# A change to a kernel

A Trainium2 kernel in raw Bass. Each change is traced through the code before it is run; then its result is given, and at the end why.

## The inputs

From the reference program:

~~~python
D_MODEL = 1024
BATCH = 1
SEQ = 256
DEPTH = 2
MIX_WIDTH = D_MODEL
SSD_HEADS = 8
SSD_HEAD_DIM = 64
SSD_INNER = SSD_HEADS * SSD_HEAD_DIM
SSD_GROUPS = 2
SSD_STATE = 128
SSD_CONV = 4
SSD_CHUNK = 256
SSD_XBC = SSD_INNER + 2 * SSD_GROUPS * SSD_STATE
SC_HEADS = 4
SC_HEAD_DIM = 64
SC_WIDTH = SC_HEADS * SC_HEAD_DIM
SC_CONV = 3
NSA_HEADS = 4
NSA_HEAD_DIM = 64
NSA_WIDTH = NSA_HEADS * NSA_HEAD_DIM
NSA_KV = NSA_HEAD_DIM
CMP_BLOCK = 32
CMP_STRIDE = 16
CMP_HIDDEN = 128
SEL_BLOCK = 64
SEL_TOPK = 16
SEL_LOCAL = 2
WINDOW = 512
Q_BLOCK = 128
ROPE_THETA = 10000.0
D_FF = 2752
FFN_CONV = 3
EPS = 1e-6
NEG = -1e30
FORCE = 1e9
IN_SIZES = (SSD_INNER, SSD_XBC, SSD_HEADS, SC_WIDTH, SC_WIDTH, SC_WIDTH, NSA_WIDTH,
            NSA_KV, NSA_KV, NSA_KV, NSA_KV, NSA_KV, NSA_KV, 3 * NSA_HEADS)
N_IN = sum(IN_SIZES)
GRID_W = 64
CTX_LEN = 256
N_MIXERS = 4
N_MOD = 9
D_FF_2 = 2816
ROPE_BASE = 10000.0
ROPE_DIM = 64
NEG_INF = -1e30
MLA_HEADS = 8
MLA_Q_RANK = 512
MLA_NOPE = 128
def setup_inputs(seed=0):
    out = dict(first_inputs(seed))
    for name, value in second_inputs(seed + 1).items():
        if name != "x":
            out[name + "_2"] = value
    return out
def setup_inputs(seed=0):
    import zlib
    import numpy as np
    out = dict(_drawn_inputs(seed))
    spreads = {}
    factors = {'ssd_d': 5.875,
     'ssd_norm_w': 3.509,
     'cmp_k_pos': 8.0,
     'cmp_v_pos': 8.0,
     'ffn_norm_w': 3.17,
     'ffn_conv_b': 3.16,
     'final_norm_w': 2.776,
     'mod_b_2': 2.872,
     'norm_g_2': 8.0,
     'final_norm_g_2': 2.802,
     'mla_q_norm_2': 8.0,
     'mla_kv_norm_2': 8.0,
     'swa_sink_2': 8.0}
    for name, (base, spread) in spreads.items():
        noise = np.random.default_rng([zlib.crc32(name.encode()), seed]).standard_normal(out[name].shape)
        drawn = base * np.exp(spread * noise) if base else spread * noise
        out[name] = jnp.asarray(drawn.astype(out[name].dtype))
    for name, factor in factors.items():
        out[name] = (out[name] * factor).astype(out[name].dtype)
    return out
~~~

## The kernel

This version passes the check below. Parts that the changes do not touch are left out, as marked.

~~~python
from contextlib import ExitStack
import concourse.bass as bass
import numpy as np
from concourse import mybir
F32 = mybir.dt.float32
F32R = mybir.dt.float32r
ALU = mybir.AluOpType
ACT = mybir.ActivationFunctionType
AXX = mybir.AxisListType.X
P = 128
DM = 1024
KD = DM // P
T = 256
# ... lines 14 to 22 left out
CMP_BLOCK, CMP_STRIDE, N_CMP = 32, 16, 15
# ... lines 24 to 41 left out
for _l in range(LAYERS):
    STAGES += [(f"l{_l}_in", 13, PANEL), (f"l{_l}_out", 4, PANEL), (f"l{_l}_up", FF1_TILES, PANEL),
# ... lines 44 to 47 left out
STAGES += ffn_stages("m0a") + [("mla_down", 4, PANEL), ("mla_o", 4, PANEL)] + ffn_stages("m0b") + ffn_stages("m1a")
STAGES += [("swa_qkv", 7, PANEL), ("swa_o", 4, PANEL), ("m1b_up", FF2_TILES, PANEL), ("m1b_down", 2 * KD, DOWN)]
# ... lines 50 to 55 stand in the diff
SPLIT_AT = {}
for _name, _count, _ in STAGES:
# ... lines 58 to 91 left out
for _k, (_name, _n, _) in enumerate(ORDER):
# ... lines 93 to 121 left out
class Chain:
    def __init__(self, eng, sem):
        self.eng, self.sem, self.n = eng, sem, 0
    def __call__(self, ins):
        self.n += 1
        ins.then_inc(self.sem, 1)
# ... lines 128 to 157 left out
def two_blocks(nc, xT, ctxT, params_d, consts_d, weights, out_d):
    ctx = ExitStack()
    with ctx:
# ... lines 161 to 169 left out
        def S(name):
            if name not in sems:
                sems[name] = ctx.enter_context(nc.semaphore(name))
            return sems[name]
# ... lines 174 to 177 left out
        H = bytes_at[0]
        bytes_at[0] += 32768
        h_wide = [sb(f"h_{n}", [P, KD, 2 * T], F32R, at=H + 16384 * i) for i, n in enumerate(("hi", "lo"))]
        h_thin = [sb(f"hx_{n}", [P, KD, T], F32R, at=H + 8192 * i) for i, n in enumerate(("hi", "lo"))]
# ... lines 182 to 188 left out
        sct = sb("sct", [P, 2, T], at=H + 26624)
# ... lines 190 to 202 left out
        eps = sb("eps", [P, 1])
        eps_squared = sb("eps_squared", [P, 1])
        first_gain = sb("first_gain", [P, KD])
        root_warm = sb("root_warm", [P, 1])
# ... lines 207 to 224 left out
        raw_end = [sb(f"raw_end_{n}", [P, RAW_W], F32R, at=A + 6144 + 2048 * i) for i, n in enumerate(("hi", "lo"))]
        cond_diag = sb("cond_diag", [P, 2, 512], at=A + 4096)
        cva = sb("cva", [P, 2, 2, T], at=H)
        raw_last = [sb(f"raw_last_{n}", [P, T], F32R, at=H + 4096 + 1024 * i) for i, n in enumerate(("hi", "lo"))]
        swS = sb("swS", [P, 2, 2, 512], at=A)
        swr = sb("swr", [P, 2, 2 * T], at=A)
        nPC = sb("nPC", [P, 2, 2, 16])
        hid_parts = sb("hid_parts", [P, P])
        pick = sb("pick", [P, 2, N_CMP])
# ... lines 234 to 238 left out
        hid = sb("hid", [P, 2, N_CMP])
        kc = sb("kc", [P, 2, N_CMP])
        vc = sb("vc", [N_CMP, 64])
        bank = [ctx.enter_context(nc.psum_tensor(f"bank{b}", [P, 512], F32)) for b in range(8)]
# ... lines 243 to 258 left out
        krq, at = region(at, 4, T)
# ... lines 260 to 266 left out
        for _ in range(2):
# ... lines 268 to 273 left out
        lat, _ = region(7 * 512 + 3840, 6, 512)
# ... lines 275 to 289 left out
        def h_of(N):
            return h_wide if N > T else h_thin
# ... lines 292 to 305 left out
            return bank[(0, 2, 3, 4, 5, 6, 0, 2)[m]]
# ... lines 307 to 312 stand in the diff
        def swa_unit(u):
            return u // 2, u % 2, slice(u % 2 * P, (u % 2 + 1) * P), halves
# ... lines 315 to 318 left out
        def _(sp):
# ... lines 320 to 322 left out
            for k, (name, n, width) in enumerate(ORDER):
# ... lines 324 to 340 left out
        def _(pool):
            for n in inv:
                nc.gpsimd.memset(inv[n][:, :], 1.0 / n).then_inc(S("fills"), 1)
            nc.gpsimd.memset(eps[:, :], EPS).then_inc(S("fills"), 1)
            nc.gpsimd.memset(eps_squared[:, :], EPS * EPS).then_inc(S("fills"), 1)
            squares_at, added = 0, 0
            for squares, adds, a, b in NORMS:
# ... lines 348 to 354 left out
                squares_at += squares
        @block.tensor
        def _(pe):
            tally = Tally()
            take = tally.take
            def mm(out, lhsT, rhs, start, stop):
                return nc.tensor.matmul(out, lhsT, rhs, start=start, stop=stop, skip_group_check=True)
# ... lines 362 to 387 left out
            def both(pair, *index):
                return tuple(x[index] for x in pair)
# ... lines 390 to 434 left out
            def stream_input(order):
                b = take("norm_split", 2 * KD)
                def ready(s, k=KD - 1):
                    pe.wait_ge(S("norm_split"), b + order.index(s) * KD + k + 1)
# ... lines 439 to 610 left out
            def mixers(l):
                L = f"l{l}"
                ready = split_input(T)
                h = h_thin
# ... lines 615 to 623 left out
                def in_steps(a, b):
                    for i in range(a, b):
                        j, t, k = i // 16, i // 8 % 2, i % 8
                        if t == k == 0:
                            held[0] = panel(L + "_in", IN_ORDER[j])
                            if j >= 3:
                                pe.wait_ge(S("in_evac"), e + (j if j > 9 else j - 1))
                        last = mm3(in_bank(j)[:, t * T:(t + 1) * T], cols(held[0], (t * KD + k) * P),
                                   both(h, slice(None), k), k == 0, k == KD - 1)
                        if t and k == KD - 1:
                            last.then_inc(S("panels_used"), 1)
                in_steps(16, 56)
                pe.wait_ge(S("consts_in"), 16)
                pe.wait_ge(S("in_evac"), e + 3)
                for i, t in enumerate((U_KCVC, U_KS, U_Q, U_Q + 1)):
                    last = mm(bank[2 + i // 2][:, (i % 2) * T:(i % 2 + 1) * T], con("rot"), U[:, t, PAD:UW], True, True)
                last.then_inc(S("rotated"), 1)
                in_steps(56, 72)
# ... lines 642 to 653 left out
                in_steps(72, 96)
# ... lines 655 to 658 left out
                for i in range(CMP_BLOCK // 2):
                    for c in range(2):
                        rows, at = 64 * c + 32 * (i % 2), (16 * c + i) * N_CMP
                        last = mm(bank[6][rows:rows + 32, 0:P], tpos[:, at:at + 32], ws[c][:, i * P:(i + 1) * P], i < 2, i >= 14)
                        if i == 15:
                            last.then_inc(S("raw_free"), 1)
                def spread_condition(i):
                    if l == 0:
                        pe.wait_ge(S("cond_diag"), 4 * i + 4)
# ... lines 668 to 673 stand in the diff
                   True, True).then_inc(S("hid_sum"), 1)
                in_steps(100, 108)
                pe.wait_ge(S("hid_ready"), l + 1)
                mm(bank[6][:, 160:160 + N_CMP], par(f"k_w2{l}"), hid[:, 0, :], True, True)
                mm(bank[6][0:N_CMP, 192:256], hid[:, 1, :], par(f"v_w2{l}"), True, True).then_inc(S("cmp_kv"), 1)
                spread_condition(0)
# ... lines 680 to 689 stand in the diff
                    for t in range(4):
                        last = nc.tensor.transpose(bank[4 + tb][:, t * P:(t + 1) * P], xc[:, t, tb * P:(tb + 1) * P], ident)
                    last.then_inc(S("x_turned"), 1)
                pe.wait_ge(S("xbc_ready"), x + 8)
                pe.wait_ge(S("kv_ready"), l + 1)
                for g in range(GROUPS):
                    if g and l == 0:
                        pe.wait_ge(S("cond_act"), 4)
                    B, C = xc[:, 4 + g, :], xc[:, 6 + g, :]
# ... lines 699 to 707 stand in the diff
                        last = mm(bank[2 + 2 * (t % 2) + h2][:, 0:T], one, acsT[at:at + HEADS, :], True, True)
                    last.then_inc(S("ssd_spread"), 1)
                def head_pair(t):
# ... lines 711 to 714 left out
                    for kb, to, at in ((0, slice(0, T), slice(0, T)), (1, slice(P, T), slice(T, 384))):
                        for h2, rows in enumerate(halves):
# ... lines 717 to 733 stand in the diff
                        pe.wait_ge(S("ssd_out"), d + 3 + u)
                    else:
                        pe.wait_ge(S("nsa_out"), n0 + u - 1)
                    if u:
                        pe.wait_ge(S("nsa_turned"), n0 + u)
                    else:
                        pe.wait_ge(S("ssd_gap"), d + 4)
                    for h2 in range(2):
                        pe.wait_ge(S("nsa_probs"), 2 * (n0 + u) + h2 + 1)
                        nc.tensor.transpose(bank[6 + u % 2][0:N_CMP, (1 + h2) * P:(2 + h2) * P], nPC[:, u % 2, h2, 0:N_CMP], ident)
                        for c in range(2 * b + 2):
                            last = nc.tensor.transpose(bank[4 + h2][:, c * P:(c + 1) * P],
                                                       nP[:, u % 2, h2, c * P:(c + 1) * P], ident)
                        last.then_inc(S("nsa_flips"), 1)
                def product(u):
                    _, b, _, _ = nsa_unit(u)
                    pe.wait_ge(S("nsa_turned"), n0 + u + 1)
                    o = bank[6 + u % 2]
                    for h2, rows in enumerate(halves):
                        mm(o[rows, 0:P], vc[:, :], nPCT[0:N_CMP, h2, :], True, False)
                    for c in range(2 * b + 2):
                        branch, kb = divmod(c, b + 1)
                        for h2, rows in enumerate(halves):
                            last = mm(o[rows, 0:P], tm[:, kb, 8 + 64 * branch:72 + 64 * branch],
                                      nPT[:, h2, c * P:(c + 1) * P], False, c == 2 * b + 1)
                    last.then_inc(S("nsa_prod"), 1)
                m = take("mixed", 8)
                r = take("res_done", KD)
                ws = {}
                def out_part(n, ks):
# ... lines 764 to 773 stand in the diff
                spread(1)
                in_steps(148, 152)
                head_pair(0)
                spread(2)
                in_steps(152, 156)
                head_pair(1)
# ... lines 780 to 820 stand in the diff
            mm(bank[7][:, 0:T], inv[1024][:, :], first_squares[:, 1, :], False, True).then_inc(S("norm_sum"), 1)
# ... lines 822 to 889 left out
            def pair_queries(p, scores=None):
# ... lines 891 to 893 left out
                for t in range(4, 7):
                    pair_tile(p, t, w, 4, (t - 4) * 512, 0).then_inc(S("pair_tile" if t < 6 else "panels_used"), 1)
                    if scores and t == 4:
                        scores()
            def pair_rot(p):
                _, qr, _, _, _ = pairs[p % 2]
                pe.wait_ge(S("pair_evac"), 7 * p + 7)
                mm(rot_bank(p)[:, 0:T], con("rot"), qr[:, 0:T], True, True).then_inc(S("pair_rot"), 1)
            def lat_scores(u):
                p, b, q, W = lat_unit(u)
                qn, qr, qrot, kn, _ = pairs[p % 2]
                if u:
                    pe.wait_ge(S("lat_max"), u)
# ... lines 907 to 916 left out
            def lat_flips(u):
                W = lat_unit(u)[3]
# ... lines 919 to 926 left out
            def lat_products(u):
                p, b, _, W = lat_unit(u)
# ... lines 929 to 964 left out
            def swa_scores(u):
                i, _, q, heads = swa_unit(u)
# ... lines 967 to 1033 left out
            def swa_products(u):
                i, _, _, heads = swa_unit(u)
# ... lines 1036 to 1056 left out
        def _(act):
            take = Tally().take
            def run(out, in_, func, **kw):
                return nc.scalar.activation(out, in_, func, **kw)
# ... lines 1061 to 1070 left out
            def entry_high(name, n, i):
# ... lines 1072 to 1075 left out
                run(k_half(w_hi[half_slot(name, n)], i), k_half(raw[slot], i), ACT.Copy).then_inc(S("high" if i else "entry_high"), 1)
            def sweep(name, count, body, after=None, defer=False, begun=0):
                for n in range(count):
                    def ahead():
                        if n < begun:
                            pass
                        elif n + 2 < count:
                            high(name, n + 2)
                        elif after and (n == count - 2 or not defer):
                            high(after, n + 2 - count)
# ... lines 1086 to 1094 left out
            def square_apart(K, src, N, o):
# ... lines 1096 to 1102 left out
                def root():
                    act.wait_ge(S("norm_sum"), c + 1)
                    run(rstd[:, 0:N], bank[o][:, 0:N], ACT.Sqrt, bias=eps[:, :]).then_inc(S("rms_done"), 1)
# ... lines 1106 to 1113 left out
            def square_by_stream():
# ... lines 1115 to 1128 left out
                def root(s):
                    act.wait_ge(S("norm_sum"), c + 1 + s)
                    run(rstd[:, s * T:(s + 1) * T], bank[7][:, s * T:(s + 1) * T], ACT.Sqrt,
                        bias=eps[:, :]).then_inc(S("rms_done"), 1)
                return wide, part, root
            def enter(after, tools, shift, first=True, x_done=None, c_half=None):
                _, part, root = tools
# ... lines 1136 to 1212 left out
            def ffn1(l, after):
# ... lines 1214 to 1231 left out
                def mid_high(n):
                    act.wait_ge(S("product_ready"), p + n + 1)
                    run(fh[:, n, :], prod[:, n % 2 * T:(n % 2 + 1) * T], ACT.Copy).then_inc(S("mid_high"), 1)
# ... lines 1235 to 1259 left out
            def down_to_streams(name, after):
# ... lines 1261 to 1272 left out
                def body(n, ahead):
                    if n == 0:
                        act.wait_ge(S("norm_sum"), c + 1)
                        run(rstd[:, T:2 * T], bank[7][:, T:2 * T], ACT.Sqrt, bias=eps[:, :]).then_inc(S("rms_done"), 1)
# ... lines 1277 to 1289 left out
                run(rstd[:, 0:T], rstd[:, 0:T], ACT.Sqrt).then_inc(S("rms_done"), 1)
                run(rstd[:, T:2 * T], bank[7][:, 0:T], ACT.Sqrt, bias=eps[:, :]).then_inc(S("rms_done"), 1)
# ... lines 1292 to 1326 left out
            def mixers(l):
# ... lines 1328 to 1332 left out
                def evacuate(j):
                    n = IN_ORDER[j]
                    panel_done(L + "_in", n)
                    src = in_bank(j)[:, :].rearrange("p (a t) -> p a t", a=2)
                    if j == 0:
                        for tb in range(2):
                            last = run(tm[:, tb, :], bank[2 + tb][:, 0:TM], ACT.Copy)
                    elif j == 1:
                        last = run(U[:, U_KCVC:U_KS + 1:2, PAD:UW], src, ACT.Copy)
                    else:
                        last = run(U[:, 2 * n - 2:2 * n, PAD:UW], src, ACT.Silu if j in (7, 8) else ACT.Copy)
                    for t in range(2) if 3 <= j < 7 else ():
                        q = 2 * (j - 3) + t
                        last = run(xc[:, q, :], src[:, t, :], ACT.Identity, scale=par(f"conv_w{l}", 4 * q + 3, 4 * q + 4),
                                   bias=par(f"conv_b{l}", q, q + 1))
                    last.then_inc(S("in_evac"), 1)
                def ahead(j):
                    high(*((L + "_in", IN_ORDER[j + 2]) if j + 2 < IN_PANELS else (L + "_out", j + 2 - IN_PANELS)))
# ... lines 1351 to 1353 left out
                def condition(i):
                    if l == 0:
                        rows = cond[:, :, :].rearrange("p s (q k) -> p s q k", k=KD)
                        act.wait_ge(S("cond_spread"), i + 1)
                        for j in range(4):
                            k, s = divmod(4 * i + j, 2)
                            last = run(rows[:, s, :, k], bank[7][:, j * P:(j + 1) * P], ACT.Silu, scale=float(DM))
                        last.then_inc(S("cond_act"), 1)
                for j in range(6):
                    evacuate(j)
# ... lines 1364 to 1370 left out
                run(hid_parts[:, :], bank[6][:, 0:P], ACT.Copy).then_inc(S("hid_copied"), 1)
                act.wait_ge(S("hid_sum"), l + 1)
                run(hid[:, :, :], bank[6][:, P:P + 2 * N_CMP].rearrange("p (c n) -> p c n", c=2),
# ... lines 1374 to 1377 left out
                evacuate(6)
# ... lines 1379 to 1382 left out
                evacuate(7)
# ... lines 1384 to 1387 left out
                evacuate(8)
                condition(3)
                nc.scalar.preload_act_table(ACT.Exp)
                d, n0 = 4 * l, 4 * l
                def ssd_gap(t):
# ... lines 1393 to 1399 left out
                    last.then_inc(S("ssd_gap"), 1)
                def ssd_exp(t):
                    act.wait_ge(S("ssd_gap"), d + t + 1)
                    p = decays[t % 2][:, :, :]
                    run(p, p, ACT.Exp, scale=-1.0).then_inc(S("ssd_exp"), 1)
                def exps(u):
                    q, W, s = u % 2, nsa_unit(u)[3], stat[:, u % 2, :]
                    act.wait_ge(S("nsa_max"), n0 + u + 1)
                    for h2 in range(2):
                        for r in range(2):
                            p, at = nP[:, q, h2, r * W:(r + 1) * W], 3 * h2 + 1 + r
                            run(p, p, ACT.Exp, bias=s[:, 6 + at:7 + at], scale=0.125, accum_out=s[:, 12 + at:13 + at])
                    for h2 in range(2):
                        p = nPC[:, q, h2, 0:N_CMP]
                        last = run(p, p, ACT.Exp, bias=s[:, 6 + 3 * h2:7 + 3 * h2], scale=0.125)
                    last.then_inc(S("nsa_exp"), 1)
                def copies(u):
                    W = nsa_unit(u)[3]
                    if u:
                        act.wait_ge(S("nsa_prod"), n0 + u)
                    for h2 in range(2):
                        act.wait_ge(S("nsa_flips"), 2 * (n0 + u) + h2 + 1)
                        run(nPT[:, h2, 0:2 * W], bank[4 + h2][:, 0:2 * W], ACT.Copy)
                    run(nPCT[0:N_CMP, :, :], bank[6 + u % 2][0:N_CMP, P:3 * P].rearrange("p (h t) -> p h t", h=2),
                        ACT.Copy).then_inc(S("nsa_turned"), 1)
                def out(u):
                    i, _, qs, _ = nsa_unit(u)
                    act.wait_ge(S("nsa_prod"), n0 + u + 1)
                    run(nsa_y[:, i, qs], bank[6 + u % 2][:, 0:P], ACT.Copy).then_inc(S("nsa_out"), 1)
                def nsa_high(i):
                    act.wait_ge(S("nsa_out"), n0 + 2 * i + 2)
                    run(h_thin[0][:, 6 + i, :], nsa_y[:, i, :], ACT.Copy).then_inc(S("mix_high"), 1)
                square_y, root_y = square_apart(4, lambda k: yss[:, k, :], T, 1)
                def squares(*ks):
# ... lines 1434 to 1439 stand in the diff
                ssd_exp(1)
                ahead(8)
                ssd_gap(2)
                ssd_exp(2)
                evacuate(9)
# ... lines 1445 to 1478 stand in the diff
            for k in range(KD):
# ... lines 1480 to 1483 left out
            run(rstd[:, 0:T], bank[7][:, 0:T], ACT.Sqrt, bias=eps[:, :]).then_inc(S("rms_done"), 1)
# ... lines 1485 to 1489 left out
            for t in range(2):
                last = run(lat[:, 4 + t, :], bank[t][:, :], ACT.Copy)
# ... lines 1492 to 1497 left out
            square_q, _ = square_apart(4, lambda k: bank[2 - k // 2 * 2 + k % 2][:, :], 2 * T, 7)
            def latents(n, i):
# ... lines 1500 to 1506 left out
                for k in (2 * n, 2 * n + 1):
                    run(lat_hi[:, k, :], lat[:, k, :], ACT.Copy).then_inc(S("q_high"), 1)
# ... lines 1509 to 1511 left out
            for k in range(2):
                act.wait_ge(S("lat_normed"), k + 1)
                run(lat_hi[:, 4 + k, :], lat[:, 4 + k, :], ACT.Copy).then_inc(S("kv_high"), 1)
# ... lines 1515 to 1518 left out
            run(key_rope, bank[2][:, :], ACT.Copy).then_inc(S("lat_evac"), 1)
            high("mla_pair0", 0)
            act.wait_ge(S("norm_sum"), take("norm_sum", 0))
            run(q_scale[:, 0, :], bank[7][:, 0:16].rearrange("p (b c) -> p b c", b=4)[:, :, 0], ACT.Sqrt,
                bias=eps[:, :]).then_inc(S("rms_done"), 1)
            def pair_evac(p, tiles):
                qn, qr, qrot, kn, vv = pairs[p % 2]
                dst = [kn[:, 0, :], kn[:, 1, :], vv[:, 0:2, :], vv[:, 2:4, :], qn[:, 0, :], qn[:, 1, :], qr]
                for t in tiles:
# ... lines 1528 to 1534 left out
                    run(dst[t], src, ACT.Copy).then_inc(S("pair_evac"), 1)
# ... lines 1536 to 1540 left out
            def lat_exps(u):
                _, b, _, W = lat_unit(u)
                s = stat[:, u % 2, :]
                act.wait_ge(S("lat_max"), u + 1)
                for h2 in range(2):
                    p = latP[:, u % 2, h2, 0:W]
# ... lines 1547 to 1549 left out
            def lat_copies(u):
                W = lat_unit(u)[3]
                if u:
                    act.wait_ge(S("lat_prod"), u)
                for h2 in range(2):
                    act.wait_ge(S("lat_flips"), 2 * u + h2 + 1)
                    run(latPT[:, h2, 0:W], bank[4 + h2][:, 0:W], ACT.Copy).then_inc(S("lat_turned"), 1)
            def lat_high(u):
                p, _, q, _ = lat_unit(u)
                act.wait_ge(S("lat_prod"), u + 1)
                run(h_wide[0][:, 2 * p:2 * p + 2, q], bank[6 + u % 2][:, 0:T].rearrange("p (h t) -> p h t", h=2),
                    ACT.Copy).then_inc(S("lat_high"), 1)
# ... lines 1562 to 1608 left out
            def swa_copies(u):
                for h2 in range(2):
# ... lines 1611 to 1613 left out
                    run(swPT[:, u % 2, h2, :], bank[4 + h2][:, :], ACT.Copy).then_inc(S("swa_turned"), 1)
            def swa_high(u):
                i, _, q, _ = swa_unit(u)
                act.wait_ge(S("swa_prod"), u + 1)
                run(h_thin[0][:, i, q], bank[6 + u % 2][:, 0:P], ACT.Copy).then_inc(S("swa_high"), 1)
# ... lines 1619 to 1631 left out
        def _(dve):
# ... lines 1633 to 1637 left out
            def low(name, n):
                dve.wait_ge(S("high"), SPLIT_AT[name, n] + 1)
                s = half_slot(name, n)
                for at in raws_of(name, n):
                    dve.wait_ge(S("raw_free"), RAW_AT[at] + RAW)
                    V.tensor_tensor(split_part(*at, w_lo[s]), landed_part(*at, raw[raw_slot(*at)]),
                                    split_part(*at, w_hi[s]).bitcast(F32), ALU.subtract).then_inc(S("raw_free"), 1)
# ... lines 1645 to 1680 left out
                    def ahead():
                        if n + 2 < count:
                            low(name, n + 2)
                        elif after and (n == count - 2 or not defer):
                            low(after, n + 2 - count)
                        if n < count - 1 or not defer:
                            chunks(name, n)
# ... lines 1688 to 1712 left out
            def input_low(f, h, k, at, shift):
                hi, lo = (x[:, k, at] for x in h)
                if shift is None:
                    ins = V.tensor_tensor(lo, f, hi.bitcast(F32), ALU.subtract)
                else:
                    ins = V.scalar_tensor_tensor(lo, f, shift, hi.bitcast(F32), ALU.add, ALU.subtract)
                ins.then_inc(S("norm_split"), 1)
# ... lines 1720 to 1792 left out
            def add_tile(k, N, gate_of, at=None):
                b = 4 + k % 2
                ins = residual_mod(k, b, *gate_of, N) if gate_of else residual_plain(k, (at(k) if at else bank[b])[:, 0:N])
                ins.then_inc(S("res_done"), 1)
# ... lines 1797 to 1818 left out
            def ffn1(l, after):
# ... lines 1820 to 1831 left out
                def product(n):
                    dve.wait_ge(S("gate_act"), ga + n + 1)
                    V.tensor_tensor(prod[:, n % 2 * T:(n % 2 + 1) * T], sil[:, n % 2, 0:T], cva[:, n % 2, 1, :],
                                    ALU.mult).then_inc(S("product_ready"), 1)
# ... lines 1836 to 1850 left out
                def tile(n, ahead):
# ... lines 1852 to 1869 left out
                    else:
                        for tap in (1, 0):
                            for half in (1, 0):
                                c = cva[:, j, half, :]
                                w = params[:, w0 + 8 * n + 4 * half + tap:w0 + 8 * n + 4 * half + tap + 1]
                                ins = V.scalar_tensor_tensor(c, ucv[:, j, half, tap:tap + T], w, c, ALU.mult, ALU.add)
                                ins.then_inc(S("dve_tap" if tap or half else "gate_ready"), 1)
# ... lines 1877 to 2036 left out
            def mixers(l):
# ... lines 2038 to 2084 left out
                def queries():
                    rs, xs = turned(U[:, U_Q:U_Q + 2, PAD:UW], 3)
                    link(V.tensor_tensor(krq[:, 2:4, :], rs, xs, ALU.add))
                def keys():
# ... lines 2089 to 2091 left out
                    if l == 0:
                        parts = ident.rearrange("p (c j n) -> p c j n", c=2, j=2)
                        V.memset(kc[:, :, :], 0.0)
                        V.tensor_tensor(pick[:, :, :], parts[:, :, 0, 0:N_CMP], parts[:, :, 1, 0:N_CMP], ALU.add)
                    low_rows, high_rows = halves
# ... lines 2097 to 2100 left out
                    V.tensor_tensor(krq[:, 0, :], rs[:, 1, :], xs[:, 1, :], ALU.add)
                    V.tensor_tensor(krq[low_rows, 1, :], rs[high_rows, 1, :], xs[high_rows, 1, :], ALU.add)
                    link(V.tensor_tensor(krq[high_rows, 1, :], rs[low_rows, 1, :], xs[low_rows, 1, :], ALU.add))
                    for c, kv in enumerate((kvr, kvv)):
                        tok = kv[:, :].rearrange("p (n j) -> p j n", j=CMP_STRIDE)
                        for half in range(2):
                            i = slice(8 * half, 8 * half + 8)
                            ps = par(f"pos{l}", 16 * c, 16 * c + 16)[:, i].unsqueeze(2).to_broadcast([P, 8, N_CMP])
                            ins = V.tensor_tensor(tpos_of[:, c, i, :], tok[:, 0:CMP_STRIDE:2, half:half + N_CMP], ps,
                                                  ALU.add)
                    ins.then_inc(S("tpos_ready"), 1)
# ... lines 2112 to 2119 left out
                def short_conv(t):
                    cc = U[:, U_SCC + t, :]
                    w = par(f"sc_w{l}", 3 * t, 3 * t + 3)
                    o = sct[:, t, :]
                    dve.wait_ge(S("in_evac"), e + 11)
                    link(V.tensor_tensor(cc[:, PAD:UW], cc[:, PAD:UW], U[:, U_SCH + t, PAD:UW], ALU.mult))
                    link(V.tensor_scalar(o, cc[:, 3:3 + T], w[:, 2:3], None, ALU.mult))
                    link(V.scalar_tensor_tensor(o, cc[:, 2:2 + T], w[:, 1:2], o, ALU.mult, ALU.add))
                    link(V.scalar_tensor_tensor(o, cc[:, 1:1 + T], w[:, 0:1], o, ALU.mult, ALU.add))
                def short_gate(t):
                    dve.wait_ge(S("in_evac"), e + IN_PANELS)
                    V.tensor_tensor(sct[:, t, :], sct[:, t, :], U[:, U_SCB + t, PAD:UW], ALU.mult).then_inc(S("sc_ready"), 1)
                def in_low(j):
                    low(f"l{l}_in", IN_ORDER[j])
# ... lines 2134 to 2136 left out
                in_low(2)
                in_low(3)
                dt_soft()
                in_low(4)
                keys()
                in_low(5)
                queries()
                conv(0)
                in_low(6)
# ... lines 2146 to 2154 left out
                in_low(7)
# ... lines 2156 to 2161 left out
                for h2, rows in enumerate(halves):
                    V.tensor_copy(kc[rows, h2, :], bank[6][rows, 160:160 + N_CMP])
                V.tensor_copy(vc[:, :], bank[6][0:N_CMP, 192:256]).then_inc(S("kv_ready"), 1)
# ... lines 2165 to 2167 left out
                in_low(8)
                conv(6)
# ... lines 2170 to 2176 stand in the diff
                keep = con("cmp_keep").rearrange("p (b t) -> p b t", b=2)
                tri = con("tri").rearrange("p (b t) -> p b t", b=2)
                def maxes(u):
                    dve.wait_ge(S("nsa_scored"), n0 + u + 1)
                    s, q, b, W = stat[:, u % 2, :], u % 2, u % 2, nsa_unit(u)[3]
                    for h2 in range(2):
                        for r in range(2):
                            at = 3 * h2 + 1 + r
# ... lines 2185 to 2191 stand in the diff
                def probs(u):
                    dve.wait_ge(S("nsa_exp"), n0 + u + 1)
                    s, q, W = stat[:, u % 2, :], u % 2, nsa_unit(u)[3]
                    i, b, _, _ = nsa_unit(u)
                    for h2 in range(2):
                        p = nPC[:, q, h2, 0:N_CMP]
                        ins = V.tensor_tensor_reduce(p, p, keep[:, b, 0:N_CMP], 1.0, 0.0, ALU.mult, ALU.add,
                                                     s[:, 12 + 3 * h2:13 + 3 * h2])
                    link(ins)
                    low_sum = s[:, 12:18].rearrange("p (h r) -> p h r", h=2)[:, :, 0]
                    link(V.tensor_scalar(low_sum, low_sum, 1e-20, None, ALU.max))
                    link(V.reciprocal(s[:, 18:24], s[:, 12:18]))
                    link(V.tensor_tensor(s[:, 24:30], s[:, 18:24], gate[:, b, 6 * i:6 * i + 6], ALU.mult))
                    for h2 in range(2):
                        p = nPC[:, q, h2, 0:N_CMP]
                        V.tensor_scalar(p, p, s[:, 24 + 3 * h2:25 + 3 * h2], None, ALU.mult)
                        for r in range(2):
                            p, at = nP[:, q, h2, r * W:(r + 1) * W], 25 + 3 * h2 + r
                            ins = V.tensor_scalar(p, p, s[:, at:at + 1], None, ALU.mult)
                        ins.then_inc(S("nsa_probs"), 1)
# ... lines 2212 to 2220 left out
                def out(t):
                    dve.wait_ge(S("ssd_y"), d + t + 1)
                    link(V.scalar_tensor_tensor(yss[:, t, :], xc[:, t, :], par(f"d_skip{l}", t, t + 1),
                                                bank[6 + t % 2][:, 0:T], ALU.mult, ALU.add))
# ... lines 2225 to 2233 stand in the diff
                    V.tensor_tensor(xdt[:, tb, :].rearrange("p (h d) -> p h d", h=HEADS),
                                    bank[4 + tb][:, :].rearrange("p (h d) -> p h d", h=HEADS), d8,
                                    ALU.mult).then_inc(S("xdt_ready"), 1)
                decay_scores(0)
# ... lines 2238 to 2243 stand in the diff
                mats(1)
                in_low(10)
# ... lines 2246 to 2271 stand in the diff
                for k in range(4):
                    V.scalar_tensor_tensor(yss[:, k, :], yss[:, k, :], par(f"ssd_norm{l}", k, k + 1), rstd[:, 0:T],
                                           ALU.mult, ALU.mult).then_inc(S("ssd_scaled"), 1)
                for k in range(4):
# ... lines 2276 to 2282 stand in the diff
                out = first_squares[:, k % 2, :]
                link(V.tensor_tensor(out, out, first_squares[:, k, :], ALU.add))
            dve.sem_inc(S("first_added"), 1)
            low("l0_in", 0)
# ... lines 2287 to 2293 left out
            low("mla_down", 1)
            normed(2, 2 * T, lambda k: lat[:, 4 + k, :], lambda k: lat[:, 4 + k, :],
                   lambda k: par("kv_norm", k, k + 1), "lat_normed")
            low("mla_down", 3)
            low("mla_pair0", 1)
# ... lines 2299 to 2304 left out
            low("mla_pair0", 0)
# ... lines 2306 to 2320 left out
            def lat_max(u):
                _, b, _, W = lat_unit(u)
                dve.wait_ge(S("lat_scored"), u + 1)
                s = stat[:, u % 2, :]
                for h2 in range(2):
                    ins = V.tensor_tensor_reduce(latP[:, u % 2, h2, 0:W], bank[h2][:, 0:W], sq_sum[:, 0:W], 1.0, -3e38,
                                                 ALU.add, ALU.max, s[:, h2:h2 + 1])
                link(ins)
                V.tensor_scalar(s[:, 2:4], s[:, 0:2], q_scale[:, 2, b:b + 1], None, ALU.mult).then_inc(S("lat_max"), 1)
            def lat_probs(u):
                W = lat_unit(u)[3]
# ... lines 2332 to 2334 left out
                for h2 in range(2):
                    p = latP[:, u % 2, h2, 0:W]
                    V.tensor_scalar(p, p, s[:, 6 + h2:7 + h2], None, ALU.mult).then_inc(S("lat_probs"), 1)
            def lat_low(u):
                p, _, q, _ = lat_unit(u)
# ... lines 2340 to 2342 left out
            low("mla_pair1", 1)
            pair_rope(0)
            low("mla_pair1", 0)
            lat_max(0)
            lat_max(1)
            lat_probs(0)
# ... lines 2349 to 2361 stand in the diff
            hp = take("half_panel", KD // 2 - 1)
            for n in range(KD // 2 - 1):
# ... lines 2364 to 2367 left out
                low(*(("mla_o", n + 2) if n < 2 else ("m0b_up0", 0)))
# ... lines 2369 to 2376 left out
            ffn2_wide("m1a", 1, 2, "swa_qkv", (1, 3), x_done=lambda: low("swa_qkv", 2), c_half=lambda: low("swa_qkv", 3))
# ... lines 2378 to 2382 left out
            def swa_keys():
                low_rows, high_rows = halves
# ... lines 2385 to 2396 left out
            for n in range(4, 7):
                low("swa_qkv", n)
# ... lines 2399 to 2403 left out
            low("swa_o", 0)
            swa_keys()
            def swa_max(u):
                i, b, _, _ = swa_unit(u)
                dve.wait_ge(S("swa_scored"), u + 1)
                s, sink = stat[:, u % 2, :], par("sink", 2 * i, 2 * i + 2)
                for h2 in range(2):
                    ins = V.tensor_tensor_reduce(swS[:, u % 2, h2, :], bank[2 * (u % 2) + h2][:, :], sq[:, b, :], 1.0, -3e38,
                                                 ALU.add, ALU.max, s[:, h2:h2 + 1])
                link(ins)
# ... lines 2414 to 2424 left out
            def swa_low(u):
                i, _, q, _ = swa_unit(u)
                dve.wait_ge(S("swa_high"), u + 1)
                V.tensor_tensor(h_thin[1][:, i, q], bank[6 + u % 2][:, 0:P], h_thin[0][:, i, q].bitcast(F32),
# ... lines 2429 to 2431 left out
            for u in range(16):
# ... lines 2433 to 2437 left out
                if u == 1:
                    low("swa_o", 1)
# ... lines 2440 to 2498 left out
def kernel(**inputs):
# ... lines 2500 to 2506 left out
    def rows(v):
# ... lines 2508 to 2513 left out
    for l in range(LAYERS):
        wi = a["w_in"][l]
        cuts = np.cumsum([INNER, XBC, HEADS, SC, SC, SC, 256] + [64] * 6 + [12])
        z, xbc, dt, scb, scc, sch, q, kc, vc, ks, vs, kw, vw, g = np.split(wi, cuts[:-1], axis=1)
# ... lines 2518 to 2587 left out
    for name, count, width, _ in STREAM:
# ... lines 2589 to 2597 left out
~~~

## The check

Each version is built for the chip and then run in the instruction-level simulator with its race detector on. The run must end, and the outputs must be finite and agree with the reference within bounds. A version can fail by a data race, a semaphore race, a deadlock, NaN or inf, wrong values, a read of memory that it has not written, or a refusal by the build. The simulator fills memory that was never written with NaN and refuses most reads of bytes that still belong to an earlier tile.

## Change 1, to the kernel above

~~~diff
--- before.py
+++ after.py
@@ -50,6 +50,7 @@
 WIDTH = {name: width for name, _, width in STAGES}
 IN_ORDER = (0, 1, 3, 7, 8, 9, 10, 11, 12, 5, 6, 4)
 IN_PANELS = len(IN_ORDER)
+MIXED = (6, 0, 1, 2, 3, 7, 4, 5)
 PAIR_W = 1536
 DOWN_ORDER, PAIR_ORDER = (2, 0, 1, 3), (1, 0)
 FIRST = {"mla_down": DOWN_ORDER[0:2]}
@@ -307,6 +308,8 @@
         def in_bank(j):
             return bank[(j + 1) % 2 if j < 9 else 0]
         halves = (slice(0, 64), slice(64, P))
+        def compressed(u):
+            return bank[1][:, 0:2 * N_CMP] if u else bank[2][:, T:T + 2 * N_CMP]
         def nsa_unit(u):
             i, b = u // 2, u % 2
             return i, b, slice(b * P, (b + 1) * P), (b + 1) * P
@@ -668,6 +671,20 @@
                         if i:
                             pe.wait_ge(S("cond_act"), i)
                         mm(bank[7][:, :], inv[1024][:, :], cond_diag[:, i % 2, :], True, True).then_inc(S("cond_spread"), 1)
+                x, d, n0 = 8 * l, 4 * l, 4 * l
+                def scores(u):
+                    i, _, qs, W = nsa_unit(u)
+                    if u == 0:
+                        pe.wait_ge(S("kv_ready"), l + 1)
+                    else:
+                        pe.wait_ge(S("nsa_max"), n0 + u)
+                    if u == 1:
+                        pe.wait_ge(S("ssd_gap"), d + 3)
+                    for r in range(2):
+                        for h2, rows in enumerate(halves):
+                            mm(bank[2 + h2][:, r * W:(r + 1) * W], krq[rows, 2 + i, qs], krq[rows, r ^ h2, 0:W], True, True)
+                    mm(compressed(u), krq[:, 2 + i, qs], kc[:, :, :].rearrange("p h n -> p (h n)"), True,
+                       True).then_inc(S("nsa_scored"), 1)
                 in_steps(96, 100)
                 pe.wait_ge(S("hid_copied"), l + 1)
                 mm(bank[6][:, P:P + 2 * N_CMP], hid_parts[:, :], pick[:, :, :].rearrange("p c n -> p (c n)"),
@@ -680,10 +697,10 @@
                 in_steps(108, 120)
                 spread_condition(1)
                 in_steps(120, 132)
+                scores(0)
                 spread_condition(2)
                 in_steps(132, 144)
                 spread_condition(3)
-                x, d, n0 = 8 * l, 4 * l, 4 * l
                 pe.wait_ge(S("xbc_ready"), x + 4)
                 pe.wait_ge(S("acs_ready"), l + 1)
                 for tb in range(2):
@@ -699,9 +716,11 @@
                     mm(bank[6 + g][:, 0:T], B[:, 0:P], C, True, True)
                     mm(bank[6 + g][:, T:384], B[:, P:T], C[:, P:T], True, True).then_inc(S("cb_ready"), 1)
                 def spread(t):
-                    if t == 1:
+                    if t == 0:
+                        pe.wait_ge(S("nsa_max"), n0 + 1)
+                    elif t == 1:
                         pe.wait_ge(S("xdt_ready"), 2 * l + 2)
-                    elif t >= 2:
+                    else:
                         pe.wait_ge(S("ssd_gap"), d + t - 1)
                     for h2, at in enumerate((0, 32)):
                         one = ident[at:at + HEADS, at + 2 * t + h2:at + 2 * t + h2 + 1].to_broadcast([HEADS, P])
@@ -717,17 +736,6 @@
                             hh = 2 * t + h2
                             last = mm(o[rows, to], xdt[:, kb, hh * 64:(hh + 1) * 64], p[:, h2, at], kb == 0, kb == 1)
                     last.then_inc(S("ssd_y"), 1)
-                def scores(u):
-                    i, _, qs, W = nsa_unit(u)
-                    if u == 0:
-                        pe.wait_ge(S("ssd_gap"), d + 3)
-                    else:
-                        pe.wait_ge(S("nsa_max"), n0 + u)
-                    for r in range(2):
-                        for h2, rows in enumerate(halves):
-                            mm(bank[2 + h2][:, r * W:(r + 1) * W], krq[rows, 2 + i, qs], krq[rows, r ^ h2, 0:W], True, True)
-                    mm(bank[1][:, 0:2 * N_CMP], krq[:, 2 + i, qs], kc[:, :, :].rearrange("p h n -> p (h n)"), True,
-                       True).then_inc(S("nsa_scored"), 1)
                 def flips(u):
                     _, b, _, _ = nsa_unit(u)
                     if u < 2:
@@ -764,10 +772,10 @@
                     for t in range(2):
                         for k in ks:
                             if n == t == 0:
-                                pe.wait_ge(S("mixed"), m + (1, 2, 3, 4, 5, 6, 7, 8)[(4, 5, 6, 0, 1, 2, 3, 7).index(k)])
+                                pe.wait_ge(S("mixed"), m + MIXED.index(k) + 1)
                             last = mm3(out_bank(2 * n + t)[:, 0:T], cols(ws[n], (t * KD + k) * P), both(h, slice(None), k),
-                                       k == 4, k == 7)
-                        if ks[-1] == 7:
+                                       k == MIXED[0], k == MIXED[-1])
+                        if ks[-1] == MIXED[-1]:
                             last.then_inc(S("panels_used" if t else "half_panel"), 1)
                 spread(0)
                 in_steps(144, 148)
@@ -780,41 +788,37 @@
                 spread(3)
                 in_steps(156, 160)
                 head_pair(2)
-                scores(0)
-                in_steps(160, 164)
+                scores(1)
+                in_steps(160, 162)
                 head_pair(3)
-                in_steps(164, 172)
-                scores(1)
                 flips(0)
+                in_steps(162, 166)
+                scores(2)
+                product(0)
+                in_steps(166, 172)
+                flips(1)
+                scores(3)
                 in_steps(172, 176)
-                product(0)
-                scores(2)
-                in_steps(176, 182)
-                flips(1)
-                in_steps(182, 186)
                 product(1)
-                scores(3)
-                in_steps(186, 192)
                 flips(2)
                 product(2)
                 pe.wait_ge(S("nsa_max"), n0 + 4)
                 norm(4, T, 512, o=1)
+                in_steps(176, 184)
                 flips(3)
+                in_steps(184, 192)
+                product(3)
                 ws[0] = panel(L + "_out", 0)
                 pe.wait_ge(S("in_evac"), e + IN_PANELS)
-                out_part(0, (4, 5))
-                product(3)
-                out_part(0, (6,))
+                out_part(0, MIXED)
                 ws[1] = panel(L + "_out", 1)
-                out_part(1, (4, 5, 6))
-                out_part(0, (0, 1, 2, 3, 7))
-                out_part(1, (0, 1, 2, 3, 7))
+                out_part(1, MIXED)
                 pe.wait_ge(S("nsa_out"), n0 + 4)
                 for n in (2, 3):
                     ws[n] = panel(L + "_out", n)
                     if n == 3:
                         pe.wait_ge(S("res_done"), r + 2)
-                    out_part(n, (4, 5, 6, 0, 1, 2, 3, 7))
+                    out_part(n, MIXED)
             pe.wait_ge(S("fills"), 5)
             pe.wait_ge(S("first_added"), 1)
             mm(bank[7][:, 0:T], inv[1024][:, :], first_squares[:, 0, :], True, False)
@@ -1434,6 +1438,7 @@
                     for k in ks:
                         act.wait_ge(S("ssd_out"), d + k + 1)
                         square_y(k)
+                exps(0)
                 ssd_gap(0)
                 ssd_exp(0)
                 ssd_gap(1)
@@ -1445,34 +1450,33 @@
                 ssd_gap(3)
                 ssd_exp(3)
                 ahead(9)
-                exps(0)
+                copies(0)
+                exps(1)
                 squares(0, 1)
-                copies(0)
-                evacuate(10)
-                exps(1)
                 out(0)
+                exps(2)
                 squares(2, 3)
                 copies(1)
-                exps(2)
+                evacuate(10)
+                exps(3)
                 out(1)
+                copies(2)
                 ahead(10)
+                nsa_high(0)
+                root_y()
+                copies(3)
+                out(2)
                 evacuate(11)
-                copies(2)
-                exps(3)
-                out(2)
-                for i in range(2):
-                    act.wait_ge(S("sc_ready"), 2 * l + i + 1)
-                    run(h_thin[0][:, 4 + i, :], sct[:, i, :], ACT.Copy).then_inc(S("mix_high"), 1)
-                ahead(11)
-                nsa_high(0)
-                copies(3)
-                root_y()
                 high_y = take("ssd_scaled", 4)
                 for k in range(4):
                     act.wait_ge(S("ssd_scaled"), high_y + k + 1)
                     run(h_thin[0][:, k, :], yss[:, k, :], ACT.Copy).then_inc(S("ssd_high"), 1)
                 out(3)
                 nsa_high(1)
+                ahead(11)
+                for i in range(2):
+                    act.wait_ge(S("sc_ready"), 2 * l + i + 1)
+                    run(h_thin[0][:, 4 + i, :], sct[:, i, :], ACT.Copy).then_inc(S("mix_high"), 1)
                 project_raw(L + "_out", L + "_up", lambda k: par(f"ffn_norm{l}", k, k + 1))
             act.wait_ge(S("fills"), 5)
             run(root_warm[:, :], eps[:, :], ACT.Sqrt)
@@ -2170,7 +2174,6 @@
                 conv(7)
                 if l == 0:
                     conditions(12, 16)
-                in_low(9)
                 d, n0 = 4 * l, 4 * l
                 causal = con("causal").rearrange("p (b t) -> p b t", b=2)
                 cadd = con("cmp_add").rearrange("p (b t) -> p b t", b=2)
@@ -2185,7 +2188,7 @@
                             V.tensor_tensor_reduce(nP[:, q, h2, r * W:(r + 1) * W], bank[2 + h2][:, r * W:(r + 1) * W],
                                                    causal[:, b, 0:W], 1.0, -3e38, ALU.add, ALU.max, s[:, at:at + 1])
                     for h2 in range(2):
-                        ins = V.tensor_tensor_reduce(nPC[:, q, h2, 0:N_CMP], bank[1][:, N_CMP * h2:N_CMP * h2 + N_CMP],
+                        ins = V.tensor_tensor_reduce(nPC[:, q, h2, 0:N_CMP], compressed(u)[:, N_CMP * h2:N_CMP * h2 + N_CMP],
                                                      cadd[:, b, 0:N_CMP], 1.0, -3e38, ALU.add, ALU.max, s[:, 3 * h2:3 * h2 + 1])
                     link(ins)
                     V.tensor_scalar(s[:, 6:12], s[:, 0:6], -0.125, None, ALU.mult).then_inc(S("nsa_max"), 1)
@@ -2225,9 +2228,11 @@
                     V.tensor_tensor(yss[:, t, :], yss[:, t, :], U[:, U_Z + t, PAD:UW], ALU.mult).then_inc(S("ssd_out"), 1)
                 def mixed_low(n):
                     src, k = (sct[:, n, :], 4 + n) if n < 2 else (nsa_y[:, n - 2, :], 4 + n)
-                    dve.wait_ge(S("mix_high"), 4 * l + n + 1)
+                    dve.wait_ge(S("mix_high"), 4 * l + (n + 2) % 4 + 1)
                     V.tensor_tensor(h_thin[1][:, k, :], src, h_thin[0][:, k, :].bitcast(F32),
                                     ALU.subtract).then_inc(S("mixed"), 1)
+                maxes(0)
+                in_low(9)
                 for tb in range(2):
                     dve.wait_ge(S("x_turned"), 2 * l + tb + 1)
                     d8 = dt.rearrange("p (b h) -> p b h", b=2)[:, tb, :].unsqueeze(2).to_broadcast([P, HEADS, 64])
@@ -2238,6 +2243,8 @@
                 decay_scores(1)
                 if l:
                     mod_part("l1_in", IN_ORDER[7], 0)
+                else:
+                    probs(0)
                 mats(0)
                 if l:
                     mod_part("l1_in", IN_ORDER[7], 1)
@@ -2246,26 +2253,20 @@
                 out(0)
                 mats(2)
                 out(1)
+                if l:
+                    probs(0)
                 mats(3)
-                maxes(0)
                 out(2)
+                maxes(1)
                 out(3)
-                probs(0)
-                maxes(1)
-                in_low(11)
+                maxes(2)
                 probs(1)
-                maxes(2)
-                short_conv(0)
-                short_conv(1)
                 probs(2)
                 maxes(3)
+                in_low(11)
+                probs(3)
+                short_conv(0)
                 low(f"l{l}_out", 0)
-                short_gate(0)
-                short_gate(1)
-                probs(3)
-                mixed_low(0)
-                mixed_low(1)
-                low(f"l{l}_out", 1)
                 mixed_low(2)
                 rms(4, T)
                 y2 = take("ssd_high", 4)
@@ -2276,7 +2277,13 @@
                     dve.wait_ge(S("ssd_high"), y2 + k + 1)
                     V.tensor_tensor(h_thin[1][:, k, :], yss[:, k, :], h_thin[0][:, k, :].bitcast(F32),
                                     ALU.subtract).then_inc(S("mixed"), 1)
+                short_conv(1)
                 mixed_low(3)
+                short_gate(0)
+                short_gate(1)
+                mixed_low(0)
+                mixed_low(1)
+                low(f"l{l}_out", 1)
                 project_raw(f"l{l}_out", f"l{l}_up", lambda k: par(f"ffn_norm{l}", k, k + 1), at=out_bank)
             for k in range(2, KD):
                 dve.wait_ge(S("first_sq"), k + 1)
@@ -2349,13 +2356,13 @@
             for u in range(16):
                 if u + 1 < 16:
                     lat_probs(u + 1)
+                if u + 2 < 16:
+                    lat_max(u + 2)
                 if u:
                     lat_low(u - 1)
                 if u % 4 >= 2 and u < 12:
                     p, n = u // 4 + 2, u % 4 - 2
                     low(*((f"mla_pair{p}", PAIR_ORDER[n]) if p < 4 else ("mla_o", n)))
-                if u + 2 < 16:
-                    lat_max(u + 2)
                 if u in (0, 5, 9):
                     pair_rope(u // 4 + 1)
             lat_low(15)
~~~

### Trace

**Step 1. Hunks in order.**
- `MIXED = (6,0,1,2,3,7,4,5)`: new k order for the output projection.
- `compressed(u)`: PSUM target of the compressed scores, bank 2 columns 256:286 for u=0, bank 1 columns 0:30 otherwise.
- PE `scores`: moved up, with waits `kv_ready`, `nsa_max`, `ssd_gap`. `scores(0)` now follows `in_steps(120, 132)`.
- PE `spread(0)`: new wait on `nsa_max`.
- PE `out_part`: `mixed` count and start/stop flags follow `MIXED`.
- PE tail: `scores`, `flips`, `product` and `in_steps(160..192)` are interleaved anew.
- ACT: `exps(0)` goes before `ssd_gap(0)`. `nsa_high(0)`, `root_y`, `copies(3)` and `out(2)` go before `evacuate(11)`. The `sct` copies go last.
- DVE: `maxes(0)` before `in_low(9)`, `probs(0)` early, `mixed_low` count `(n + 2) % 4 + 1`, short convolution late.
- DVE latent loop: `lat_max(u + 2)` before `lat_low(u - 1)`.

**Step 2. Are banks 2 and 3 free for the early `scores(0)`?**
The earlier contents are the rotated products, read by DVE in `keys()` and `queries()`. Both precede the `kv_ready` increment on DVE, and `scores(0)` waits for `kv_ready >= l + 1`. W is 128, so columns 0:256 are used, and `compressed(0)` takes 256:286 of bank 2 without overlap. Each matmul is a group of its own, so clearing the written bits destroys no data. The K=128 product shares rows 0:64 with the bank 2 writer before it, so it is not on a separate row tile. `kc` is filled before `kv_ready`. Bank 2 is written again by `spread(0)`, which waits for `nsa_max >= n0 + 1`, incremented after DVE's reads. That closes it.

**Step 3. Does `scores(1)` collide?**
It writes banks 2 and 3, columns 0:512, and bank 1. `spread(2)` used banks 2 and 3; its reader is `ssd_gap(2)`, giving d+3, and `if u == 1: pe.wait_ge(S("ssd_gap"), d + 3)` covers it. Bank 1 last held input panel j=8. `evacuate(8)` stands before `ssd_gap(2)` on ACT, a strict FIFO, so the same wait covers it. `scores(2)` and `scores(3)` wait for `nsa_max` n0+2 and n0+3. `norm(..., o=1)` waits for n0+4.

**Step 4. Can the new interleaving lock up?**
- `flips(0)` needs `ssd_out` d+3 (DVE `out(2)`), `ssd_gap` d+4 and `probs(0)`. None of them needs later PE work.
- `scores(2)` needs `maxes(1)`, which needs `scores(1)` and on DVE stands behind `mats(3)` and `out(2)`.
- `product(0)` needs `copies(0)`. `flips(1)` needs `probs(1)`, fed by `exps(1)`, which follows `copies(0)` on ACT, and `ssd_out` d+4 from `out(3)`.
- `scores(3)` needs `maxes(2)`. `product(1)` needs `copies(1)`, preceded by `exps(2)` and `squares(2, 3)`, both satisfied.
- `product(2)` needs `copies(2)`, preceded by `evacuate(10)` (panel complete at step 175), `exps(3)` (from `maxes(3)`) and `out(1)`. All of these come from earlier PE work.
No cycle shows in the printed waits. Slot waits inside `high` and `panel` are partly left out.

**Step 5. Are the two-deep `nP`, `nPC` and `stat` slots safe?**
`maxes(2)` overwrites slot 0, which `flips(0)` reads. It waits for `nsa_scored` n0+3 from `scores(2)`, after `flips(0)` on PE, where matmuls complete in program order. `maxes(3)` stands likewise behind `flips(1)` through `scores(3)`. The byte placement of `nP` is left out, so an alias met by the earlier `maxes(0)` cannot be judged.

**Step 6. Does the `mix_high` count match its producers?**
ACT increments in the order `nsa_high(0)`, `nsa_high(1)`, sct 0, sct 1, so 4l+1 to 4l+4. `mixed_low(2)` waits for 1, (3) for 2, (0) for 3, (1) for 4. DVE then increments `mixed` for k = 6, 0, 1, 2, 3, 7, 4, 5, exactly `MIXED`. The start flag is on k=6 and the stop on k=5. The counts agree.

**Step 7. Does `nsa_high(0)` overwrite something still in use?**
It runs `run(h_thin[0][:, 6 + i, :], nsa_y[:, i, :], ACT.Copy)`, writing `h_thin[0][:, 6, :]`. The PE input projection has `h = h_thin` and `both(h, slice(None), k)` in `in_steps`. For the last panel, j=11, step 176 has t=0, k=0; step 182 has k=6; step 190 has t=1, k=6. So steps 182 and 190 read `h_thin[0][:, 6, :]`.

The old ACT order was `evacuate(11)` and then `nsa_high(0)`. `evacuate(11)` calls `panel_done` for that panel, whose increment is on step 191, so every read of `h_thin` was finished before the first mix write.

The new ACT order is `copies(2)`, `ahead(10)`, `nsa_high(0)`, `root_y()`, `copies(3)`, `out(2)`, `evacuate(11)`. Which wait now stands between step 190 and the write?
- `act.wait_ge(S("nsa_out"), n0 + 2)` is met by ACT's own `out(1)`, behind `product(1)`, which PE issues after step 175.
- `copies(2)` waits for `nsa_flips` from `flips(2)`, also ahead of `in_steps(176, 184)`.
- `ahead(10)` is the split of the first output panel. Its slot wait is not printed. With a lead of two panels, it can replace the slot of j=10, which ends at step 175; nothing printed asks for panel 11.
So nothing orders the ACT write after PE steps 182 and 190.

**Step 8. Does PE's own order rescue this?**
Between `flips(2)` and step 176 PE also waits for `product(2)`'s `nsa_turned` n0+3, which `copies(2)` raises. That releases PE at the very moment ACT goes on to `ahead(10)` and `nsa_high(0)`. The two then run side by side; `in_steps(176, 184)` additionally needs only `evacuate(10)` and the split panel. If ACT wins, the last input panel (short-convolution B) multiplies attention output in place of normalised input.

On DVE, `mixed_low(2)` writes `h_thin[1][:, 6, :]` after `mix_high` 4l+1 and `low(out, 0)`; again no wait names step 190. The later `ssd_high` writes on ACT do stand behind `evacuate(11)`, as do `nsa_high(1)` and the `sct` copies. Only k=6 is exposed.

**Step 9. The latent loop.**
`lat_max(u + 2)` now precedes `lat_low(u - 1)`. The PE loop that would show whether scores wait on the low parts is left out, so it is not judged.

**Step 10. Weighing.**
Score banks, slot reuse and semaphore counts close. What stays open is the copy of the first attention pair into `h_thin[0][:, 6, :]` while the last input panel still reads it. The write lost its ordering behind `evacuate(11)`, and the race detector should report an unordered write against PE reads already in layer 0. Wrong values may follow on some schedules but rank behind. The forecast is a data race in SBUF.

Verdict before the run: it fails with a data race (chance of passing: 6 in 100).

### Result

The version failed with a data race.

~~~text
RaceCondition: Single-core race (core 0)
READ(sb_hx_hi_60) without proper synchronization with prior op WRITE(sb_hx_hi_60) which is Activation instruction #141, but this READ is only synchronized with Activation instructions through #139.
Prior Instruction I-16276 : ACT Activation wait:S[nsa_out]>=2 out=[dt.float32r@sb_hx_hi_60_set+1536:[[2048, 128], [1, 256]]] in=[dt.float32@sb_mid_71_set+1039:[[11264, 128], [1, 256]], 0, 1, 0] func=ActivationFunctionType.Copy  update:S[mix_high]++1
Current Instruction I-2018 :  PE Matmult out=[dt.float32@bank0_set:[[512, 128], [1, 256]]] in=[dt.float32r@sb_hx_hi_60_set+1536:[[2048, 128], [1, 256]], dt.float32r@sb_w_hi1_54_set+768:[[2048, 128], [1, 128]]] start_tensor_calc=False stop_tensor_calc=False tile_size=(128, 128) tile_position=(0, 0) 
~~~

## Trying a fix

Step 7 found this fault. ACT #141, waiting on nsa_out >= 2, is nsa_high(0) writing h_thin[0][:, 6, :] at element 1536. PE I-2018 reads that slice with weights at 768, which is step 182; PE is synchronized only through #139. The write must follow evacuate(11).

~~~diff
--- before.py
+++ after.py
@@ -1463,9 +1463,9 @@
                 copies(2)
                 ahead(10)
-                nsa_high(0)
                 root_y()
                 copies(3)
                 out(2)
                 evacuate(11)
+                nsa_high(0)
                 high_y = take("ssd_scaled", 4)
                 for k in range(4):
~~~

evacuate(11) waits for the increment on step 191, so ACT's write follows every input read, and mixed_low(2) inherits that order through mix_high. PE reaches step 191 with out(1), copies(2) and probs(3), none needing nsa_high(0). It still precedes the ssd_scaled waits, so rms cannot lock up, and the mix_high counts stay. The unseen latent loop and layer 1 aliases may hide a second fault, so the chance stays below certain. Chance of passing: 80 in 100.

The patched version passed the check.

The run confirms that placing `nsa_high(0)` after `evacuate(11)` cures the race, though the patched version was not run on a chip. The same move puts `mixed_low(2)` behind the panel, through `mix_high`. It gives up the overlap of this one copy with the last input panel; `root_y()`, `copies(3)` and `out(2)` stay early. "must follow evacuate(11)" is too strong: a direct wait on that panel's last matmul would also do.

## Why change 1 failed

The Trainium skill's architecture page gives the rule: the engines run in parallel and only semaphores order them. Before the change, `evacuate(11)` with its `panel_done` stood ahead of `nsa_high(0)` in ACT's order, and the increment that it awaits sits on the panel's last matmul, so every read of the slice was finished. The body of `panel_done` is left out, so its wait is inferred here; the patched version, which relies on it, passed. A chip is exposed too: if the copy lands first, attention output replaces normalised input in the last panel.

The trace in hindsight. The forecast was right: steps 7 and 8 decided it, and both hold.

The slot wait inside `ahead(10)` is left out, and the trace guessed that it does not ask for panel 11; the message agrees that it orders nothing here. The patched version keeps the early score banks, the `nP` placement and the moved `lat_max`, and it passed the check with them, although no run tested any of them alone.

To carry over. When a write into a buffer that another engine still reads is moved ahead of the wait that covered those reads, such as a projection's last evacuation, look for another wait that covers the final read of the bytes written.
